# A change to a kernel

A Trainium2 kernel in raw Bass. Each change is traced through the code before it is run; then its result is given, and at the end why.

## The inputs

From the reference program:

~~~python
D_MODEL = 1024
BATCH = 1
SEQ = 1024
DEPTH = 1
RET_HEADS = 4
RET_HEAD_DIM = D_MODEL // 2 // RET_HEADS
RET_WIDTH = RET_HEADS * RET_HEAD_DIM
RET_CHUNK = 128
DN_HEADS = 4
DN_HEAD_DIM = D_MODEL // 2 // DN_HEADS
DN_WIDTH = DN_HEADS * DN_HEAD_DIM
DN_CHUNK = 64
CONV_WIDTH = 4
ROPE_THETA = 10000.0
N_GROUPS = 4
EXPERTS_PER_GROUP = 8
N_EXPERTS = N_GROUPS * EXPERTS_PER_GROUP
TOP_K = 2
D_EXPERT = D_MODEL // 2
N_MOD = 6
NORM_EPS = 1e-6
IN_COLS = 4 * RET_WIDTH + 4 * DN_WIDTH + 2 * DN_HEADS
GRID_W = 64
NA_HEAD_DIM = 64
NA_WIDTH = D_MODEL // 2
NA_HEADS = NA_WIDTH // NA_HEAD_DIM
NA_KH = 8
NA_KW = 16
GLA_HEADS = 4
GLA_VAL_WIDTH = D_MODEL - NA_WIDTH
GLA_DV = GLA_VAL_WIDTH // GLA_HEADS
GLA_DK = GLA_DV // 2
GLA_KEY_WIDTH = GLA_HEADS * GLA_DK
GLA_GATE_RANK = 16
GLA_GATE_NORM = 16.0
GLA_CHUNK = 64
D_MIX = NA_WIDTH + GLA_VAL_WIDTH
D_FF = 4 * D_MODEL
D_IN = sum(IN_SPLITS)
EPS = 1e-6
_drawn_inputs = setup_inputs
def setup_inputs(seed=0):
    out = dict(first_inputs(seed))
    for name, value in second_inputs(seed + 1).items():
        if name != "x":
            out[name + "_2"] = value
    return out
def setup_inputs(seed=0):
    import zlib
    import numpy as np
    out = dict(_drawn_inputs(seed))
    spreads = {}
    factors = {'dn_norm_w': 3.976,
     'norm2_w': 2.831,
     'b_group': 3.707,
     'b_expert': 5.624,
     'final_norm_w': 4.217,
     'ln_mix_g_2': 3.141,
     'na_rpb_2': 143.125,
     'gla_gate_bias_fwd_2': 4.309,
     'gla_gate_bias_bwd_2': 4.503,
     'gla_norm_g_2': 20.675,
     'ln_ff_g_2': 10.845,
     'ln_final_g_2': 21.625}
    for name, (base, spread) in spreads.items():
        noise = np.random.default_rng([zlib.crc32(name.encode()), seed]).standard_normal(out[name].shape)
        drawn = base * np.exp(spread * noise) if base else spread * noise
        out[name] = __import__('jax').numpy.asarray(drawn.astype(out[name].dtype))
    for name, factor in factors.items():
        out[name] = (out[name] * factor).astype(out[name].dtype)
    return out
~~~

## The kernel

This version passes the check below. Parts that the changes do not touch are left out, as marked.

~~~python
import itertools
import math
from collections import namedtuple
from contextlib import ExitStack
import numpy as np
import concourse.bass as bass
from concourse import mybir
F32 = mybir.dt.float32
I32 = mybir.dt.int32
U32 = mybir.dt.uint32
ALU = mybir.AluOpType
ACT = mybir.ActivationFunctionType
AX = mybir.AxisListType
ds = bass.ds
P = 128
T = 1024
D = 1024
NT = T // P
NK = D // P
BANK = 512
# ... lines 21 to 25 left out
DC = 64
GROUPS, PER_GROUP = 4, 8
NE = GROUPS * PER_GROUP
DE = D // 2
FULLS = 2 * T // (P // 2 + 1)
BLOCKS = FULLS + NE // 2
# ... lines 32 to 40 left out
KB = 1024
MAP_BASE, MAP_END = 16512, 212800
KEPT = 6 * P + 2 + 8 + W
EARLY_AT, TABLES_AT, A_AT, N_AT, U_AT = 3584, 11136, 11904, 11904 + 32 * KB, 11904 + 64 * KB
# ... lines 45 to 78 left out
        m.inc = (sem, step)
# ... lines 80 to 83 left out
    def up(self):
        self.made += 1
        return Mark(self.sem, self.made * self.step, self.step)
# ... lines 87 to 90 left out
class Program:
# ... lines 92 to 94 left out
        self.V, self.A, self.G = self.flag("vector_order"), self.flag("scalar_order"), self.flag("gpsimd_order")
        self.barrier = Signal(nc.alloc_semaphore("barrier"), "barrier")
# ... lines 97 to 121 left out
    def meet(self, sync=True, behind=False):
        nc = self.nc
        engines = (nc.tensor, nc.vector, nc.scalar, nc.gpsimd) + ((nc.sync,) if sync else ())
        for engine in engines:
            m = self.barrier.up()
            engine.drain().then_inc(*m.inc)
        for engine in engines if sync else engines + (nc.sync,) * behind:
            engine.wait_ge(*m)
# ... lines 130 to 138 left out
def wide(ap, axis, n):
    shape = list(ap.shape)
    shape.insert(axis, n)
    return ap.unsqueeze(axis).broadcast_to(shape)
# ... lines 143 to 160 left out
def spread(dram, n, parts=P):
# ... lines 162 to 164 left out
def transposes(k, bank, src, n=4):
    for h in range(n):
        t = k.nc.tensor.transpose(bank[:, h * P:(h + 1) * P], src[:, h * P:(h + 1) * P], k.c("ident"))
# ... lines 168 to 172 left out
    g.tensor_tensor(ss, ss, k.c("minus_half")[:, 0:ss.shape[1]], ALU.pow).then_inc(*done.up().inc)
# ... lines 174 to 227 left out
def front_bank(k, ph, step, pair):
    first = ((0, 2), (6, 4))[ph % 2][step % 2]
    return k.bank[first + pair]
def front_early_load(k, s, b, h, n):
    src = k.io["w_ada"][n * P:(n + 1) * P, 0:2 * D].rearrange("r (j h c) -> r j h c", j=2, h=2)[:, :, h, :]
    k.nc.sync.dma_start(b.early[h][n // 2][:, n % 2, :, :], src).then_inc(*front_early_piece(s, h, n)[0].up().inc)
def front_bias_load(k, s, b, rest):
    sy = k.nc.sync
# ... lines 236 to 244 left out
    sy, n = k.nc.sync, q % RING
# ... lines 246 to 253 left out
def front_x_load(k, s, b, i, n=1):
    rows = k.io["x"][i * P:(i + n) * P, :].rearrange("(m p) c -> p m c", p=P)
    k.nc.sync.dma_start(b.x[:, i:i + n, :], rows).then_inc(*front_x_got(s, i).up().inc)
def front_w_load(k, s, b, ph, role, eng):
    got, (kh, nh) = (s.w_11, s.w_21, s.w_12, s.w_22)[role], ((0, 0), (1, 0), (0, 1), (1, 1))[role]
# ... lines 259 to 265 left out
    at = ph * BANK + nh * 2 * P
    cols = k.io["w_in"][kh * BANK:(kh + 1) * BANK, at:at + 2 * P].rearrange("(k p) c -> p k c", p=P)
    eng.dma_start(front_blocks(b, ph)[role][:, :, :], cols).then_inc(*got.up().inc)
def front_sync(k, s, b, kept, early, cols, mod_rows):
    sy, io = k.nc.sync, k.io
# ... lines 271 to 330 left out
def front_early_vector(k, s, b, h):
    v = k.nc.vector
    part = b.acc[:, h * D:(h + 1) * D].rearrange("p (j c) -> p j c", j=2)
    for q in range(NK):
        got, landed = front_early_piece(s, h, q)
# ... lines 336 to 340 left out
    v, V, f = k.nc.vector, k.V, slice(4 * h, 4 * h + 4)
# ... lines 342 to 357 left out
    m, at = 4 * th + 2 * pair, ph * BANK + nh * 2 * P
# ... lines 359 to 362 left out
    v, before = k.nc.vector, {1: 0, 4: 3, 5: 2}[step]
# ... lines 364 to 386 left out
    v, V = k.nc.vector, k.V
# ... lines 388 to 436 left out
        src = k.bank[front_turn_banks(i)[1]][:, (f - 4) * P:(f - 3) * P]
# ... lines 438 to 442 left out
        src = k.bank[front_turn_banks(i)[0]][:, f * P:(f + 1) * P]
# ... lines 444 to 492 left out
        at = h * D + n * P
# ... lines 494 to 517 left out
def keep_warm(k, n, bank=0):
    for _ in range(n):
        k.nc.tensor.matmul(k.bank[bank][:, :], k.c("ones"), k.kept[:, 0:BANK], start=True, stop=True)
# ... lines 521 to 582 left out
    for at, bank in (((2 * D, 5), (2 * D + BANK, 6), (5 * D, 7)), ((5 * D + BANK, 4),))[n]:
        pe.matmul(k.bank[bank][:, :], k.c("ones"), b.acc[:, at:at + BANK], start=True, stop=True).then_inc(*s.rest_made.up().inc)
def rotary_vector(k, s, b):
    v, V = k.nc.vector, k.V
    two_pi = 2.0 * np.pi
    parts, rest = [], two_pi
# ... lines 589 to 593 left out
    ang, cnt, red = b.ang[:, :, :], b.cnt[:, :, :], b.red[:, :, :]
# ... lines 595 to 605 left out
        src = ang
# ... lines 607 to 623 left out
    at = lambda name, kb, n: [k.at(f"r_{name}{j}", front_at(kb) + j * n * 4, P, n) for j in range(2)]
# ... lines 625 to 638 left out
    k.meet(sync=False, behind=True)
    k.retire(s)
def retention_sync(k, s, rpb_rows, conv_s, conv_b):
    sy = k.nc.sync
# ... lines 643 to 687 left out
    v, V = k.nc.vector, k.V
    gamma = [1.0 - 2.0 ** (-5.0 - h) for h in range(RH)]
    bank = k.bank[3 * n:3 * n + 3]
# ... lines 691 to 758 left out
    bank = k.bank[3 * n:3 * n + 3]
# ... lines 760 to 772 left out
        src = bank[2][:, :].rearrange("p (h t) -> p h t", h=RH)
# ... lines 774 to 777 left out
    bank = k.bank[3 * n:3 * n + 3]
# ... lines 779 to 815 left out
    cols = w[:, col0 + n * P:col0 + (n + 1) * P].rearrange("(k p) c -> p k c", p=P)
# ... lines 817 to 844 left out
    sy, io = k.nc.sync, k.io
# ... lines 846 to 851 left out
    sy, io = k.nc.sync, k.io
# ... lines 853 to 880 left out
        src = bass.AP(rpb_rows.tensor, rpb_rows.offset + h * (2 * KH - 1) * W * RW + W - 1, [[RW - 1, W], [W * RW, 2 * KH - 1], [1, W]])
# ... lines 882 to 890 left out
def thin_side(h, rows):
    return slice(h * P // 2, h * P // 2 + rows)
# ... lines 893 to 911 left out
def delta_gates_turn(k, s, b):
    pe = k.nc.tensor
    for m in range(NT):
        side = thin_side(m // 4, 2 * RH)
# ... lines 916 to 937 left out
def delta_conv_scalar(k, s, b, dtok, d):
    a, A = k.nc.scalar, k.A
    for h in range(2):
        side = thin_side(h, 2 * RH)
# ... lines 942 to 981 left out
    v, V = k.nc.vector, k.V
# ... lines 983 to 1027 left out
def delta_conv_gpsimd(k, s, b, dtok, z, d, ahead):
# ... lines 1029 to 1033 left out
    for j in range(12):
        rows = dtok[:, :, j * P:(j + 1) * P]
# ... lines 1036 to 1061 left out
STREAMS = 4
# ... lines 1063 to 1071 left out
def delta_begin(k, hT, dtok, z, d, deltaT):
    unit = lambda name, at: k.at(name, at, P, BANK)[:, :]
    places = [hT[:, f, h * BANK:(h + 1) * BANK] for f in range(NK) for h in range(2)] + [unit(f"d_wide{n}", front_at(48 + 2 * n)) for n in range(10 * STREAMS - 2 * NK)]
    tiles = [DeltaTile(*places[10 * n:10 * n + 10], k.at(f"d_ss{n}", front_at(101.75) + 32 * n, P, RH)[:, :]) for n in range(STREAMS)]
# ... lines 1076 to 1080 left out
def delta(k, dtok, z, d, deltaT, res_s, res_b, ahead):
    one, tiles, state = ahead.one, ahead.tiles, ahead.state
# ... lines 1083 to 1099 left out
    v, V = k.nc.vector, k.V
    bank = delta_banks(k, n)
# ... lines 1102 to 1129 left out
        v.scalar_tensor_tensor(heads(U), heads(b.dec), -1.0, wide(k.c("ident"), 1, RH), ALU.mult, ALU.add).then_inc(*mu.inc)
# ... lines 1131 to 1133 left out
        v.scalar_tensor_tensor(heads(X), heads(bank[0][:, :]), -1.0, wide(k.c("ident"), 1, RH), ALU.mult, ALU.add).then_inc(*mx.inc)
# ... lines 1135 to 1167 left out
    bank = delta_banks(k, n)
# ... lines 1169 to 1200 left out
        src = bank[0][:, :].rearrange("p (h t) -> p h t", h=RH)
# ... lines 1202 to 1240 left out
    bank = delta_banks(k, n)
# ... lines 1242 to 1328 left out
    sy = k.nc.sync
    for h, (got, tiles) in enumerate(((s.w_got_0, (0, 1, 2)), (s.w_got_1, (2, 3, 4, 5)))):
# ... lines 1331 to 1342 left out
    sy = k.nc.sync
    for n, got in enumerate((s.x_got_0, s.x_got_1, s.x_got_2, s.x_got_3)):
# ... lines 1345 to 1355 left out
def residual_tensor(k, s, b, retT, deltaT, hT, route_s, route_w):
# ... lines 1357 to 1366 left out
            t.then_inc(*s.out_made.up().inc)
        if m:
            residual_turn(k, s, b, m - 1)
# ... lines 1370 to 1377 stand in the diff
    pe, at = k.nc.tensor, 4 + 2 * (m % 2)
    pe.wait_ge(*s.xn_ready(m + 1))
    if m >= 2:
        pe.wait_ge(*s.half_0_out(4 * (m - 1)))
    transposes(k, k.bank[at], b.xn[m % 2][:, 0:BANK]).then_inc(*s.turned_0.up().inc)
    if m >= 2:
        pe.wait_ge(*s.half_1_out(4 * (m - 1)))
    transposes(k, k.bank[at + 1], b.xn[m % 2][:, BANK:]).then_inc(*s.turned_1.up().inc)
def residual_vector(k, s, b, hT, affine):
    v = k.nc.vector
    for m in range(NT + 1):
# ... lines 1389 to 1395 left out
        if m:
            v.wait_ge(*s.turned_1(m))
            for f in range(4, NK):
                src = k.bank[5 + 2 * ((m - 1) % 2)][:, (f - 4) * P:(f - 3) * P]
                v.tensor_scalar(hT[:, f, (m - 1) * P:m * P], src, affine[:, 2, f:f + 1], affine[:, 3, f:f + 1], ALU.mult, ALU.add).then_inc(*s.half_1_out.up().inc)
# ... lines 1401 to 1412 left out
def residual_scalar(k, s, b, hT, affine):
    a = k.nc.scalar
    for m in range(NT + 1):
        if m < NT:
# ... lines 1417 to 1421 left out
            a.activation(xn, x, ACT.Square, scale=D ** -0.5, accum_out=ss).then_inc(*s.squared.up().inc)
            a.wait_ge(*s.squared(m + 1))
            a.wait_ge(*s.rstd(m + 1))
            a.activation(xn, x, ACT.Copy, scale=ss).then_inc(*s.xn_ready.up().inc)
        if m:
            a.wait_ge(*s.turned_0(m))
# ... lines 1428 to 1435 stand in the diff
        RouteWeights(k.at("route_w", front_at(82), P, NK, NL), k.at("route_b", front_at(84), P, NL))
def route_load(k, s, b):
    sy, io = k.nc.sync, k.io
    sy.dma_start(b.w[:, :, 0:GROUPS], io["w_group"].rearrange("(k p) c -> p k c", p=P)).then_inc(*s.w_group_loaded.up().inc)
    sy.dma_start(b.w[:, :, GROUPS:], io["w_expert"].rearrange("(k p) c -> p k c", p=P)).then_inc(*s.w_expert_loaded.up().inc)
# ... lines 1441 to 1453 stand in the diff
    known = route_vector(k, s, loads, b, gates, where, tokens, experts)
    k.meet(sync=False)
    k.retire(s)
    return known
def packed(k, stage, at):
    def area(name, *shape, dt=F32):
        nonlocal at
        at += -at % 32
        made = k.at(f"{stage}_{name}", at, P, *shape, dt=dt)
# ... lines 1463 to 1491 stand in the diff
                pe.wait_ge(*s.places_ready(n // 4 + 1))
            t = pe.matmul(k.bank[3][:, 0:BLOCKS], b.hp[:, n, j, :], b.hb[:, n, j, :], start=n + j == 0, stop=n + j == NT)
# ... lines 1494 to 1504 stand in the diff
    a.activation(b.a2[:, :], b.a2[:, :], ACT.Exp).then_inc(*s.ratio_exp.up().inc)
# ... lines 1506 to 1511 stand in the diff
    v.tensor_tensor(picked, lg[:, :, GROUPS:].rearrange("p m (g e) -> p m g e", g=GROUPS), wide(b.eq[:, :, 0:GROUPS], 3, PER_GROUP), ALU.mult).then_inc(*V.up().inc)
    v.wait_ge(*V.now())
    v.tensor_reduce(b.sel[:, :, :], picked.rearrange("p m g e -> p m e g"), AX.X, ALU.add).then_inc(*V.up().inc)
    v.tensor_scalar(a2, ixf[:, :, 0:1].squeeze(2), float(PER_GROUP), None, ALU.mult).then_inc(*V.up().inc)
    v.wait_ge(*V.now())
    for n in range(NT):
        v.max(top[:, n, :], b.sel[:, n, :]).then_inc(*V.up().inc)
    v.wait_ge(*V.now())
    for n in range(NT):
        v.max_index(ix[:, n, :], top[:, n, :], b.sel[:, n, :]).then_inc(*V.up().inc)
    v.wait_ge(*V.now())
    v.tensor_copy(ixf[:, :, 0:2], ix[:, :, 0:2]).then_inc(*V.up().inc)
    v.wait_ge(*V.now())
    v.tensor_tensor(ixf[:, :, 0:2], ixf[:, :, 0:2], wide(a2, 2, 2), ALU.add).then_inc(*V.up().inc)
    v.wait_ge(*V.now())
    v.tensor_tensor(a2, top[:, :, 1:2].squeeze(2), top[:, :, 0:1].squeeze(2), ALU.subtract).then_inc(*s.ratio_ready.up().inc)
    v.wait_ge(*s.ratio_exp(1))
    v.scalar_tensor_tensor(a3, a2, 1.0, a1, ALU.add, ALU.mult).then_inc(*V.up().inc)
    v.wait_ge(*V.now())
    v.reciprocal(gates[:, :, 0:1].squeeze(2), a3).then_inc(*V.up().inc)
    v.wait_ge(*V.now())
    v.tensor_tensor(gates[:, :, 1:2].squeeze(2), gates[:, :, 0:1].squeeze(2), a2, ALU.mult).then_inc(*V.up().inc)
    for j in range(2):
        v.tensor_tensor(b.hot[:, j], wide(k.c("row")[:, 0:NE], 1, NT), ixf[:, :, j:j + 1].broadcast_to([P, NT, NE]), ALU.is_equal).then_inc(*V.up().inc)
    v.wait_ge(*V.now())
    v.tensor_tensor(b.both[:, :, :], b.hot[:, 0], b.hot[:, 1], ALU.add).then_inc(*V.up().inc)
    v.memset(b.earlier[:, 0, :], 0.0).then_inc(*V.up().inc)
    for n in range(NT):
        v.wait_ge(*V.now())
        m = s.chosen_ready.up() if n == NT - 1 else V.up()
        v.tensor_tensor(b.earlier[:, n + 1, :], b.earlier[:, n, :], b.both[:, n, :], ALU.add).then_inc(*m.inc)
    known = route_blocks_vector(k, s, b, experts)
    route_places_vector(k, s, b, where)
    for h in range(2):
        m = slice(4 * h, 4 * h + 4)
        hb, row = b.hb[:, m].rearrange("p m j c -> p (m j) c"), k.c("row")
        v.tensor_tensor(hb, wide(row[:, 0:BLOCKS], 1, 8), wide(b.blk_of[:, m].rearrange("p m j -> p (m j)"), 2, BLOCKS), ALU.is_equal).then_inc(*V.up().inc)
# ... lines 1549 to 1557 stand in the diff
    v, V = k.nc.vector, k.V
    lg, gp, top, ix, ixf = b.lg, b.gp, b.top, b.ix, b.ixf
# ... lines 1560 to 1568 stand in the diff
    v.wait_ge(*V.now())
    for n in range(NT):
        v.max(top[:, n, :], gp[:, n, :]).then_inc(*V.up().inc)
    v.wait_ge(*V.now())
    for n in range(NT):
        v.max_index(ix[:, n, :], top[:, n, :], gp[:, n, :]).then_inc(*V.up().inc)
    v.wait_ge(*V.now())
    v.tensor_copy(ixf[:, :, 0:1], ix[:, :, 0:1]).then_inc(*V.up().inc)
    v.tensor_tensor(gp[:, :, 0:GROUPS], gp[:, :, 0:GROUPS], top[:, :, 0:1].broadcast_to([P, NT, GROUPS]), ALU.subtract).then_inc(*s.group_shifted.up().inc)
    v.wait_ge(*s.group_exp(1))
    v.tensor_reduce(b.a1[:, :], gp[:, :, 0:GROUPS], AX.X, ALU.add).then_inc(*V.up().inc)
    v.tensor_tensor(b.eq[:, :, 0:GROUPS], wide(k.c("row")[:, 0:GROUPS], 1, NT), ixf[:, :, 0:1].broadcast_to([P, NT, GROUPS]), ALU.is_equal).then_inc(*V.up().inc)
def route_blocks_vector(k, s, b, experts):
    v, V = k.nc.vector, k.V
    rows, row = k.bank[2][:, 0:NE], k.c("row")
    v.wait_ge(*s.ranks_made(1))
    v.tensor_scalar(b.low[:, :], rows, -float(P // 2), None, ALU.add).then_inc(*V.up().inc)
    v.memset(b.upto0[:, :, 0:16], 0.0).then_inc(*V.up().inc)
    v.memset(b.upto1[:, :, 0:16], 0.0).then_inc(*V.up().inc)
    v.wait_ge(*V.now())
    v.tensor_tensor(b.cnt[:, :, :], b.low[:, :].unsqueeze(2).broadcast_to([P, NE, NT]), wide(k.c("steps"), 1, NE), ALU.is_gt).then_inc(*V.up().inc)
# ... lines 1590 to 1600 left out
        src, dst = ((b.upto0, b.upto1), (b.upto1, b.upto0))[n % 2]
# ... lines 1602 to 1606 left out
    v.tensor_scalar(b.blk[:, 0:2, :], total, k.c("token")[:, 0:1], None, ALU.is_le).then_inc(*V.up().inc)
# ... lines 1608 to 1610 left out
    v.tensor_scalar(b.ef[:, 0:FULLS], k.c("ident")[:, 0:FULLS], b.left[:, 0:1], None, ALU.mult).then_inc(*V.up().inc)
    v.tensor_scalar(b.ef[:, FULLS:], k.c("ident")[:, 0:NE], b.left[:, 1:2], None, ALU.mult).then_inc(*s.counts_ready.up().inc)
# ... lines 1613 to 1630 left out
def route_places_vector(k, s, b, where):
    v, V = k.nc.vector, k.V
    ranks = k.bank[1][:, 0:NT * NE].rearrange("p (m e) -> p m e", m=NT)
    in_full, in_half, place = b.lines[:, 0, :], b.lines[:, 1, :], b.place[:, :, :]
# ... lines 1635 to 1664 left out
SAME = 15
def experts_units():
# ... lines 1667 to 1670 left out
    units, load = [], 0
    for column, pair in order:
# ... lines 1673 to 1675 left out
UNITS = experts_units()
UNIT_OF_LOAD = [u for u, (_, loads, _) in enumerate(UNITS) for _ in loads]
def experts_pass(k, scale, shift, tokens, experts, known, xn, ys, indices, begin_next):
# ... lines 1679 to 1684 left out
    s = k.on("idx_ready up_made half_0_turned hid_turned half_1_turned down_made silu_ready hidT_out half_0_out y_out_a hid_ready half_1_out y_out_v",
# ... lines 1686 to 1688 left out
    experts_gpsimd(k, s, b, tokens, experts, xn, indices)
    experts_tensor(k, s, b, experts)
    experts_scalar(k, s, b, experts, scale, shift, ys)
    experts_vector(k, s, b, experts, scale, shift)
    k.nc.sync.wait_ge(*s.down_made(BLOCKS))
# ... lines 1694 to 1700 stand in the diff
def used_blocks(engine, experts):
    at = FULLS + NE
    return [engine.value_load(experts[0:1, at + n:at + n + 1], min_val=0, max_val=(NE, NE, 2 * NE)[n]) for n in range(3)]
def group_used(used, at):
    column, _, pair = UNITS[min(at, BLOCKS - 1)]
    return used[2] > (2 * (column - FULLS) if pair else max(2 * (column - 2), 0))
def unit_used(used, unit):
    column, _, pair = unit
    return used[1] > 2 * (column - FULLS) if pair else used[0] > column
def experts_loaded(s):
    return (s.up_loaded_0, s.up_loaded_1, s.up_loaded_2), (s.gate_loaded_0, s.gate_loaded_1, s.gate_loaded_2), (s.down_loaded_0, s.down_loaded_1, s.down_loaded_2)
def experts_sync(k, s, b, experts, known):
    sy = k.nc.sync
# ... lines 1714 to 1716 left out
    for n in range(SETS):
        for got in experts_loaded(s):
            sy.wait_ge(*got[n].now())
def experts_load_group(k, s, b, experts, used, at):
    sy = k.nc.sync
# ... lines 1722 to 1727 left out
    with sy.Else():
        first = UNITS[at][1][0]
        for got in experts_loaded(s):
            for n in range(SETS):
                before, after = (len([x for x in loads if x % SETS == n]) for loads in (range(first), range(first, len(UNIT_OF_LOAD))))
                if before:
                    sy.wait_ge(*got[n](before))
                sy.sem_inc(got[n].sem, 16 * after)
def experts_load(k, s, b, experts, used, u):
    sy, io = k.nc.sync, k.io
    up, gate, down = experts_loaded(s)
    column, loads, pair = UNITS[u]
    there = unit_used(used, UNITS[u])
    if not pair and 1 < column < SAME:
        there = sy.value_load(experts[0:1, KNOWN + column - 1:KNOWN + column], min_val=0, max_val=1) > 0
    tables = [2 * column - FULLS + h if pair else column for h in range(len(loads))]
    which = [sy.value_load(experts[0:1, table:table + 1], min_val=0, max_val=NE - 1) for table in tables]
    for load, e in zip(loads, which):
        n = load % SETS
        if load >= SETS:
            sy.wait_ge(*s.up_made(4 * (UNIT_OF_LOAD[load - SETS] + 1)))
            sy.wait_ge(*up[n](load // SETS))
# ... lines 1750 to 1757 stand in the diff
        if load >= SETS:
            sy.wait_ge(*s.down_made(UNIT_OF_LOAD[load - SETS] + 1))
            sy.wait_ge(*down[n](load // SETS))
        rows = io["w2"][ds(e, 1)].squeeze(0).rearrange("(k p) f -> p k f", p=P)
        sy.dma_start(b.w2[n][:, :, :], rows, cond=there, bounds_check="skip_entire_dma").then_inc(*down[n].up().inc)
def experts_rows_got(s):
    return (s.rows_got_0, s.rows_got_1, s.rows_got_2, s.rows_got_3, s.rows_got_4, s.rows_got_5)
def experts_gpsimd(k, s, b, tokens, experts, xn, indices):
    g = k.nc.gpsimd
    g.tensor_copy(b.idx[:, :, 0:1].squeeze(2), tokens[:, :]).then_inc(*s.idx_ready.up().inc)
    g.wait_ge(*s.idx_ready(1))
    for at in range(ROWS_AHEAD):
# ... lines 1770 to 1773 left out
def experts_gather(k, s, b, xn, at):
    g, n = k.nc.gpsimd, at % ROWS_AHEAD
    got, column = experts_rows_got(s)[n], UNITS[at][0] if at < BLOCKS else BLOCKS
    if at >= ROWS_AHEAD:
# ... lines 1778 to 1784 stand in the diff
    if at == BLOCKS - 1:
        experts_gather(k, s, b, xn, BLOCKS)
        experts_gathers_done(k, s, BLOCKS + 1)
# ... lines 1788 to 1793 left out
def experts_gathers_done(k, s, issued):
    for n, got in enumerate(experts_rows_got(s)):
        k.nc.gpsimd.wait_ge(*got(len(range(n, issued, ROWS_AHEAD))))
# ... lines 1797 to 1800 left out
        t = k.nc.tensor.transpose(k.bank[half][:, q * P:(q + 1) * P], b.rows[at % ROWS_AHEAD][:, f:f + D - NK + 1:NK], k.c("ident"))
# ... lines 1802 to 1805 left out
def experts_blocks(engine, used, work, skip, rest, at=0):
# ... lines 1807 to 1816 left out
    with engine.Else():
        rest(at, BLOCKS - at)
def experts_matmul(pe, out, xT, weights, start, stop):
    if len(weights) == 1:
        return pe.matmul(out, xT, weights[0], start=start, stop=stop)
    for h, w in enumerate(weights):
        tokens = slice(h * P // 2, (h + 1) * P // 2)
        t = pe.matmul(out[tokens, :], xT[:, tokens], w, start=start, stop=stop)
    return t
def experts_tensor(k, s, b, experts):
# ... lines 1827 to 1833 stand in the diff
    def work(at):
        n, loads = at % 2, UNITS[at][1]
        sets = [load % SETS for load in loads]
        for load in loads:
            pe.wait_ge(*up[load % SETS](load // SETS + 1))
        pe.wait_ge(*s.half_0_out(4 * (at + 1)))
        pe.wait_ge(*s.half_1_out(4 * (at + 1)))
        for part in range(2):
            cols = slice(part * HALF, (part + 1) * HALF)
            for j, w in enumerate((b.w1, b.w3)):
                if part == 0 and j:
                    for load in loads:
                        pe.wait_ge(*gate[load % SETS](load // SETS + 1))
# ... lines 1847 to 1862 left out
        for load in loads:
# ... lines 1864 to 1895 left out
        dst, src = b.xsT[n][:, f, :], k.bank[half][:, q * P:(q + 1) * P]
# ... lines 1897 to 1982 left out
RANK = 16
# ... lines 1984 to 1991 left out
def mix_signals(k):
    return k.on("x_summed squared_1 rstd_1 x_normed squared_2 rstd_2 xn_ready turned_0 turned_1 half_0_out half_1_out projected r_out qk_out v_out idx_ready eps_added",
                "x_got_0 x_got_1 x_got_2 x_got_3 x_stored_0 x_stored_1 x_stored_2 x_stored_3 w_got_0 w_got_1 w_got_2 norm_got", "y0_got_0 y1_got_0 y0_got_1 y1_got_1", way="_mix")
# ... lines 1995 to 1998 left out
def mix_x_load(k, s, b, x_dram, i):
    queue = k.nc.sync if i < 4 else k.nc.scalar
    queue.dma_start(b.x[i % 4][:, :], x_dram[i * P:(i + 1) * P, :]).then_inc(*mix_x_got(s)[i % 4].up().inc)
def mix_load(k, s, b, j):
# ... lines 2003 to 2011 stand in the diff
    for j in (1, 2):
        mix_load(k, s, b, j)
    for i in (2, 3):
        mix_x_load(k, s, b, x_dram, i)
def mix(k, s, b, x_dram, x_out, y_rows):
    mix_sync(k, s, b, x_dram)
    mix_gpsimd(k, s, b, y_rows)
# ... lines 2019 to 2021 left out
def mix_indices(k, s, b):
    g = k.nc.gpsimd
    for i in range(NT):
        for j in range(2):
            g.tensor_copy(b.idx[2 * i + j][:, :], b.where[:, i, j:j + 1]).then_inc(*s.idx_ready.up().inc)
def mix_gather(k, s, b, y_rows, i):
    g, n = k.nc.gpsimd, i % 2
    got = ((s.y0_got_0, s.y1_got_0), (s.y0_got_1, s.y1_got_1))[n]
    if i >= 2:
        g.wait_ge(*s.x_summed(i - 1))
    for j in range(2):
        g.wait_ge(*s.idx_ready(2 * i + j + 1))
        if i >= 2:
            g.wait_ge(*got[j](i // 2))
        g.indirect_dma_start(out=b.y[n][j][:, :], out_offset=None, in_=y_rows[:, :],
# ... lines 2037 to 2044 stand in the diff
        g.wait_ge(*s.squared_2(i + 1))
        inverse_root(k, b.ss[:, 4 * i + 1:4 * i + 2], s.eps_added, s.rstd_2)
# ... lines 2047 to 2053 stand in the diff
    for i in range(NT):
        if i + 2 < NT:
            mix_vector_rows(k, s, b, i + 2)
        for j, (done, cols) in enumerate(((s.qk_out, slice(0, BANK)), (s.v_out, slice(BANK, 2 * BANK)))):
# ... lines 2058 to 2063 left out
def mix_vector_rows(k, s, b, i):
    v, V, n = k.nc.vector, k.V, i % 2
    y0, y1, x, gt = b.y[n][0][:, :], b.y[n][1][:, :], b.x[i % 4][:, :], b.gates[:, i, :]
    got = ((s.y0_got_0, s.y1_got_0), (s.y0_got_1, s.y1_got_1))[n]
    v.wait_ge(*got[0](i // 2 + 1))
# ... lines 2069 to 2071 left out
    v.wait_ge(*got[1](i // 2 + 1))
# ... lines 2073 to 2075 left out
    m = V.up()
    v.tensor_tensor(y0, y0, b.gate2[:, :], ALU.mult).then_inc(*m.inc)
    v.wait_ge(*m)
    v.wait_ge(*mix_x_got(s)[i % 4](i // 4 + 1))
# ... lines 2080 to 2085 stand in the diff
    v = k.nc.vector
    v.wait_ge(*s.turned_1(i + 1))
    for q in range(4):
# ... lines 2089 to 2094 stand in the diff
    for i in range(NT):
        if i + 2 < NT:
            mix_scalar_rows(k, s, b, x_dram, x_out, i + 2)
# ... lines 2098 to 2103 left out
def mix_scalar_rows(k, s, b, x_dram, x_out, i):
# ... lines 2105 to 2112 left out
    a.activation(xn, x, ACT.Square, scale=D ** -0.5, accum_out=b.ss[:, 4 * i:4 * i + 1]).then_inc(*s.squared_1.up().inc)
    a.wait_ge(*s.x_normed(i + 1))
    a.wait_ge(*s.squared_1(i + 1))
    a.dma_start(x_out[i * P:(i + 1) * P, :], x).then_inc(*mix_x_stored(s)[i % 4].up().inc)
    a.activation(xn, x, ACT.Square, scale=D ** -0.5, accum_out=b.ss[:, 4 * i + 1:4 * i + 2]).then_inc(*s.squared_2.up().inc)
    a.wait_ge(*s.squared_2(i + 1))
    a.wait_ge(*s.rstd_2(i + 1))
    a.activation(xn, x, ACT.Copy, scale=b.ss[:, 4 * i + 1:4 * i + 2]).then_inc(*s.xn_ready.up().inc)
def mix_scalar_turned(k, s, b, i):
    a = k.nc.scalar
    a.wait_ge(*s.turned_0(i + 1))
# ... lines 2124 to 2129 stand in the diff
        if i == 0:
            mix_turn(k, s, b, 1)
        if i + 2 < NT:
            mix_turn(k, s, b, i + 2)
def mix_turn(k, s, b, i):
    pe = k.nc.tensor
    pe.wait_ge(*s.xn_ready(i + 1))
    if i:
        pe.wait_ge(*s.half_0_out(4 * i))
        pe.wait_ge(*s.half_1_out(4 * i))
    transposes(k, k.bank[6], b.xn[i % 2][:, 0:BANK]).then_inc(*s.turned_0.up().inc)
    transposes(k, k.bank[7], b.xn[i % 2][:, BANK:]).then_inc(*s.turned_1.up().inc)
def mix_project(k, s, b, i):
    pe = k.nc.tensor
    pe.wait_ge(*s.half_0_out(4 * (i + 1)))
    pe.wait_ge(*s.half_1_out(4 * (i + 1)))
    for j, at in enumerate(CHUNKS):
# ... lines 2147 to 2161 left out
    sy, io = k.nc.sync, k.io
# ... lines 2163 to 2170 left out
def decay(k, s, b, mix_s, nT):
# ... lines 2172 to 2178 left out
    for h in range(2):
        side = thin_side(h, 2 * RANK)
# ... lines 2181 to 2187 left out
    for m in range(NT):
        bank = k.bank[(m + 2) % 6]
# ... lines 2190 to 2192 left out
        side = thin_side(m // 4, 2 * RANK)
# ... lines 2194 to 2213 left out
    at = lambda name, kb, *shape: k.at(f"g_{name}{n}", U_AT + 112 * KB + n * (10 * KB + 64) + kb * KB, P, *shape)
# ... lines 2215 to 2252 left out
    sy, io = k.nc.sync, k.io
# ... lines 2254 to 2256 left out
    for at in range(4):
        if at >= 2:
            sy.wait_ge(*d.unit_made(NT + 4 * (at - 1)))
        cols = io["w_in_2"][:, at * 2 * P:(at + 1) * 2 * P].rearrange("(k p) c -> p k c", p=P)
# ... lines 2261 to 2264 left out
    for lo, n, src in ((0, NT, near.val_even[W:P, 0:NT, :]), (W, NT - 1, near.val_even[0:W, 1:NT, :])):
# ... lines 2266 to 2270 left out
        bank = k.bank[6 + u % 2]
# ... lines 2272 to 2308 left out
    v, V = k.nc.vector, k.V
    bank = k.bank[3 * n:3 * n + 3]
# ... lines 2311 to 2375 left out
    bank = k.bank[3 * n:3 * n + 3]
# ... lines 2377 to 2420 left out
def gla_tensor(k, s, b, qkvr, la, n):
    pe = k.nc.tensor
    bank = k.bank[3 * n:3 * n + 3]
# ... lines 2424 to 2427 left out
    for r in range(NT):
# ... lines 2429 to 2459 left out
        for p in range(2):
            cols = slice(p * 2 * DV, (p + 1) * 2 * DV)
            for q in range(2):
                rows = slice(q * DC, (q + 1) * DC)
# ... lines 2464 to 2469 left out
        for j, q in enumerate(gla_halves(n)):
            rows = slice(q * DC, (q + 1) * DC)
# ... lines 2472 to 2507 left out
        at = slice(i * W, (i + 1) * W)
# ... lines 2509 to 2520 left out
    v, V, sc, st = k.nc.vector, k.V, b.sc[n], b.st[n]
# ... lines 2522 to 2551 left out
    pe, bank = k.nc.tensor, k.bank[n]
# ... lines 2553 to 2586 left out
    for m, got in enumerate(out_x_got(s)):
# ... lines 2588 to 2602 left out
    pe, at = k.nc.tensor, out_turn_banks(m)
# ... lines 2604 to 2628 left out
        src = k.bank[out_turn_banks(m) + 1][:, (f - 4) * P:(f - 3) * P]
# ... lines 2630 to 2634 left out
        src = k.bank[out_turn_banks(m)][:, f * P:(f + 1) * P]
# ... lines 2636 to 2639 left out
    for got in out_x_got(s):
# ... lines 2641 to 2653 left out
    a, x, xn, ss = k.nc.scalar, b.x[m][:, :], b.xn[m % 2][:, :], b.ss[:, m:m + 1]
# ... lines 2655 to 2657 left out
    a.activation(xn, x, ACT.Square, scale=D ** -0.5, accum_out=ss).then_inc(*s.squared.up().inc)
    a.wait_ge(*s.squared(m + 1))
    a.wait_ge(*s.rstd(m + 1))
    a.activation(xn, x, ACT.Copy, scale=ss).then_inc(*s.xn_ready.up().inc)
# ... lines 2662 to 2707 left out
def mlp_load(k, s, b, ph, role):
    sy, q = k.nc.sync, (ph - 1) // 2
# ... lines 2710 to 2716 left out
        src = k.io["w_out_2"][kh * BANK:(kh + 1) * BANK, nh * BANK:(nh + 1) * BANK]
# ... lines 2718 to 2721 left out
    got = (s.w_got_0, s.w_got_1, s.w_got_2, s.w_got_3)[role]
# ... lines 2723 to 2744 left out
def mlp_operands(b, hT, ph):
# ... lines 2746 to 2749 left out
    tokens = (quadrant(xT, 0, 0), quadrant(xT, 1, 0), sums[1], sums[0], quadrant(xT, 0, 1), s4, quadrant(xT, 1, 1))
    return tokens, (b11, b21, e2, e1, b12, b22, b21)
TURN_AFTER = {(0, 6, 0): (0, 1), (0, 6, 1): (2,), (0, 6, 2): (3,), (1, 0, 1): (4,), (1, 0, 2): (5,), (1, 0, 3): (6,), (1, 1, 0): (7,)}
def mlp_tensor(k, s, b, out_s, out_b):
    pe = k.nc.tensor
    for ph in range(PHASES):
        tokens, weights = mlp_operands(b, out_b.hT, ph)
# ... lines 2757 to 2926 left out
def build(nc, io, out):
    with ExitStack() as ctx:
# ... lines 2929 to 2933 left out
        kept, early = k.at("consts", 0, P, KEPT), k.at("early_consts", EARLY_AT, P, ends[-1] - KEPT)
# ... lines 2935 to 2937 left out
        dram = lambda name, *shape: nc.dram_tensor(name, list(shape), F32, kind="Internal").ap()
        xn_rows, y_rows = dram("xn_rows", T, D), dram("y_rows", BLOCKS * P, D)
        x_rows = [dram(f"x_rows{n}", T, D) for n in range(2)]
# ... lines 2941 to 2944 left out
        where, tokens = k.at("where", TABLES_AT + 192, P, NT, 2, dt=U32), k.at("tokens", TABLES_AT + 256, P, BLOCKS + 1, dt=U32)
# ... lines 2946 to 2957 left out
        delta_conv(k, conv_s, conv_b, hT, dtok, z, d, rpb_rows, bias_rows, zero, y_rows, ahead)
        res_s = residual_signals(k)
        delta(k, dtok, z, d, deltaT, res_s, res_b, ahead)
        route_s, route_w = route_loads(k)
        residual(k, res_s, res_b, retT, deltaT, hT, affine, x_rows[0], xn_rows, route_s, route_w)
        known = route(k, route_s, route_w, hT, gates, where, tokens, experts)
# ... lines 2964 to 2970 stand in the diff
        decay(k, decay_s, decay_b, mix_s, mix_b.nT)
        near_s = gla(k, mix_s, mix_b, decay_s, decay_b, bias_rows, near)
        k.retire(mix_s + decay_s + experts_s)
        out_s, out_b = out_signals(k), out_areas(k, near, mix_b.qkvr, cols)
# ... lines 2975 to 2977 left out
        out_sync(k, out_s, out_b, x_rows[1])
# ... lines 2979 to 3011 left out
~~~

## The check

Each version is built for the chip and then run in the instruction-level simulator with its race detector on. The run must end, and the outputs must be finite and agree with the reference within bounds. A version can fail by a data race, a semaphore race, a deadlock, NaN or inf, wrong values, a read of memory that it has not written, or a refusal by the build. The simulator fills memory that was never written with NaN and refuses most reads of bytes that still belong to an earlier tile.

## Change 1, to the kernel above

~~~diff
--- before.py
+++ after.py
@@ -1370,8 +1370,8 @@
     pe.wait_ge(*route_s.w_group_loaded(1))
     pe.wait_ge(*route_s.w_expert_loaded(1))
     pe.wait_ge(*s.rows_gated(2 * (NT - 1)))
-    pe.wait_ge(*s.half_0_out(16))
-    pe.wait_ge(*s.half_1_out(16))
+    pe.wait_ge(*s.half_0_out(4 * (NT - 2)))
+    pe.wait_ge(*s.half_1_out(4 * (NT - 2)))
     route_project(k, route_w.w, hT, 0)
     residual_turn(k, s, b, NT - 1)
 def residual_turn(k, s, b, m):
@@ -1428,8 +1428,9 @@
             for f in range(4):
                 src = k.bank[4 + 2 * ((m - 1) % 2)][:, f * P:(f + 1) * P]
                 a.activation(hT[:, f, (m - 1) * P:m * P], src, ACT.Identity, scale=affine[:, 2, f:f + 1], bias=affine[:, 3, f:f + 1]).then_inc(*s.half_0_out.up().inc)
-Route = namedtuple("Route", "wr br lg eq gp top ix ixf sel hot both a1 a2 a3 earlier cnt low left upto0 upto1 first lines whole blk ef place w2 row_of blk_of parts hp hb pos lT fresh")
+Route = namedtuple("Route", "wr br lg eq gp top ix ixf sel hot both a1 a2 a3 earlier cnt low left upto0 upto1 first lines whole blk ef place w2 row_of blk_of parts hp hb pos lT fresh below")
 NL = GROUPS + NE
+NO_TOKEN = 4 * T
 RouteWeights = namedtuple("RouteWeights", "w b")
 def route_loads(k):
     return k.on("", "w_group_loaded w_expert_loaded b_group_loaded b_expert_loaded", way="_route"), \
@@ -1441,13 +1442,13 @@
     sy.dma_start(b.b[:, 0:GROUPS], spread(io["b_group"], GROUPS)).then_inc(*s.b_group_loaded.up().inc)
     sy.dma_start(b.b[:, GROUPS:], spread(io["b_expert"], NE)).then_inc(*s.b_expert_loaded.up().inc)
 def route(k, loads, weights, h2T, gates, where, tokens, experts):
-    early, late, wait = packed(k, "route", N_AT), packed(k, "route", N_AT + 144 * KB), packed(k, "route", N_AT + 32 * KB)
+    early, late, wait = packed(k, "route", N_AT), packed(k, "route", N_AT + 144 * KB), packed(k, "route", A_AT)
     b = Route(weights.w, weights.b, early("logits", NT, NL), early("eq", NT, NE), early("gp", NT, 8), early("top", NT, 8), early("ix", NT, 8, dt=U32),
               early("ixf", NT, 8), early("sel", NT, PER_GROUP), late("hot", 2, NT, NE), early("both", NT, NE), late("a1", NT), late("a2", NT), late("a3", NT),
               early("earlier", NT + 1, NE), early("cnt", NE, NT), early("low", NE), early("left", NE), early("upto0", 2, NE + 16), early("upto1", 2, NE + 16),
               late("first", 2, NE), late("lines", 2, NE), late("whole", NE), early("blk", FULLS + NE, NE), early("ef", FULLS + NE), late("place", NT, NE),
               late("w2", NT, NE), late("row_of", NT, 2), late("blk_of", NT, 2), late("parts", 2, NT, 2, dt=U32), wait("hp", NT, 2, P), wait("hb", NT, 2, BLOCKS),
-              late("pos", NT, 2), early("lT", T), early("fresh", SAME - 1))
+              late("pos", NT, 2), early("lT", BANK), early("fresh", SAME - 1), late("below", NT))
     s = k.on("columns_made columns_out logits_made group_shifted group_exp ratio_ready ratio_exp chosen_ready ranks_made counts_ready counts_laid places_ready places_read")
     route_tensor(k, s, b, h2T)
     route_scalar(k, s, b)
@@ -1463,29 +1464,36 @@
         at += 4 * math.prod(shape)
         return made
     return area
-def route_project(k, w, h2T, h):
+ROUTE_SIDES = ((0, 1, 2, 6), (3, 4, 5, 7))
+def route_project(k, w, h2T, late):
+    cols = slice(3 * P, BANK) if late else slice(0, 3 * P)
     for f in range(NK):
-        t = k.nc.tensor.matmul(k.bank[h][thin_side(h, NL), :], w[:, f, :], h2T[:, f, h * BANK:(h + 1) * BANK], start=f == 0, stop=f == NK - 1)
+        for h, tiles in enumerate(ROUTE_SIDES):
+            at = tiles[3 if late else 0] * P
+            rows = h2T[:, f, at:at + cols.stop - cols.start]
+            t = k.nc.tensor.matmul(k.bank[h][thin_side(h, NL), cols], w[:, f, :], rows, start=f == 0, stop=f == NK - 1)
     return t
 def route_tensor(k, s, b, h2T):
     pe = k.nc.tensor
     route_project(k, b.wr, h2T, 1).then_inc(*s.columns_made.up().inc)
-    for m in range(NT):
-        side = thin_side(m // 4, NL)
-        pe.wait_ge(*s.columns_out(m // 4 + 1))
-        t = pe.transpose(k.bank[(2, 6)[m // 4]][:, m * NL:(m + 1) * NL], b.lT[side, m * P:(m + 1) * P], k.c("ident")[side, side])
+    for late in range(2):
+        for h in range(2):
+            side = thin_side(h, NL)
+            pe.wait_ge(*s.columns_out(2 * late + h + 1))
+            for n in (3,) if late else range(3):
+                t = pe.transpose(k.bank[(2, 6)[h]][:, n * NL:(n + 1) * NL], b.lT[side, n * P:(n + 1) * P], k.c("ident")[side, side])
     t.then_inc(*s.logits_made.up().inc)
     pe.wait_ge(*s.ratio_ready(1))
-    keep_warm(k, 3, 7)
+    keep_warm(k, 2, 7)
     pe.wait_ge(*s.chosen_ready(1))
     flat = lambda ap: ap.rearrange("p m e -> p (m e)")
     pe.matmul(k.bank[1][:, 0:NT * NE], k.c("before"), flat(b.both[:, :, :]), start=True, stop=False)
     pe.matmul(k.bank[1][:, 0:NT * NE], k.c("ones"), flat(b.earlier[:, 0:NT, :]), start=False, stop=True)
     pe.matmul(k.bank[2][:, 0:NE], k.c("ones"), b.earlier[:, NT, :], start=True, stop=True).then_inc(*s.ranks_made.up().inc)
-    keep_warm(k, 8, 7)
+    keep_warm(k, 4, 7)
     pe.wait_ge(*s.counts_ready(1))
     pe.matmul(k.bank[5][:, 0:FULLS + NE], k.c("ones"), b.ef[:, :], start=True, stop=True).then_inc(*s.counts_laid.up().inc)
-    keep_warm(k, 10, 7)
+    keep_warm(k, 7, 7)
     for n in range(NT):
         for j in range(2):
             if n % 4 == j == 0:
@@ -1494,11 +1502,12 @@
     t.then_inc(*s.places_read.up().inc)
 def route_scalar(k, s, b):
     a = k.nc.scalar
-    for h in range(2):
-        side = thin_side(h, NL)
-        if h:
+    for cols in (slice(0, 3 * P), slice(3 * P, BANK)):
+        if cols.start:
             a.wait_ge(*s.columns_made(1))
-        a.activation(b.lT[side, h * BANK:(h + 1) * BANK], k.bank[h][side, :], ACT.Copy).then_inc(*s.columns_out.up().inc)
+        for h in range(2):
+            side = thin_side(h, NL)
+            a.activation(b.lT[side, cols], k.bank[h][side, cols], ACT.Copy).then_inc(*s.columns_out.up().inc)
     a.wait_ge(*s.group_shifted(1))
     a.activation(b.gp[:, :, 0:GROUPS], b.gp[:, :, 0:GROUPS], ACT.Exp).then_inc(*s.group_exp.up().inc)
     a.wait_ge(*s.ratio_ready(1))
@@ -1506,6 +1515,7 @@
 def route_vector(k, s, loads, b, gates, where, tokens, experts):
     v, V = k.nc.vector, k.V
     lg, gp, top, ix, ixf, a1, a2, a3 = b.lg, b.gp, b.top, b.ix, b.ixf, b.a1[:, :], b.a2[:, :], b.a3[:, :]
+    v.tensor_scalar(b.below[:, :], k.c("token"), -float(NO_TOKEN), None, ALU.add).then_inc(*V.up().inc)
     route_groups_vector(k, s, loads, b)
     v.wait_ge(*V.now())
     picked = b.both[:, :, :].rearrange("p m (g e) -> p m g e", g=GROUPS)
@@ -1549,9 +1559,9 @@
         v.tensor_tensor(b.hp[:, m].rearrange("p m j c -> p (m j) c"), wide(row, 1, 8), wide(b.row_of[:, m].rearrange("p m j -> p (m j)"), 2, P), ALU.is_equal).then_inc(*V.up().inc)
         v.wait_ge(*V.now())
         hb = b.hb[:, m].rearrange("p m j c -> p m (j c)")
-        v.tensor_tensor(hb, hb, wide(k.c("token")[:, m], 2, 2 * BLOCKS), ALU.mult).then_inc(*s.places_ready.up().inc)
+        v.tensor_tensor(hb, hb, wide(b.below[:, m], 2, 2 * BLOCKS), ALU.mult).then_inc(*s.places_ready.up().inc)
     v.wait_ge(*s.places_read(1))
-    v.tensor_copy(tokens[:, 0:BLOCKS], k.bank[3][:, 0:BLOCKS]).then_inc(*V.up().inc)
+    v.tensor_scalar(tokens[:, 0:BLOCKS], k.bank[3][:, 0:BLOCKS], float(NO_TOKEN), None, ALU.add).then_inc(*V.up().inc)
     v.memset(tokens[:, BLOCKS:], 0).then_inc(*V.up().inc)
     return known
 def route_groups_vector(k, s, loads, b):
@@ -1560,9 +1570,10 @@
     v.wait_ge(*s.logits_made(1))
     v.wait_ge(*loads.b_group_loaded(1))
     v.wait_ge(*loads.b_expert_loaded(1))
-    for h in range(2):
-        src = k.bank[(2, 6)[h]][:, 4 * h * NL:4 * (h + 1) * NL].rearrange("p (m e) -> p m e", e=NL)
-        v.tensor_tensor(lg[:, 4 * h:4 * h + 4, :], src, wide(b.br[:, :], 1, 4), ALU.add).then_inc(*V.up().inc)
+    for h, tiles in enumerate(ROUTE_SIDES):
+        src = k.bank[(2, 6)[h]][:, 0:4 * NL].rearrange("p (m e) -> p m e", e=NL)
+        v.tensor_tensor(lg[:, tiles[0]:tiles[2] + 1, :], src[:, 0:3], wide(b.br[:, :], 1, 3), ALU.add).then_inc(*V.up().inc)
+        v.tensor_tensor(lg[:, tiles[3]:tiles[3] + 1, :], src[:, 3:4], wide(b.br[:, :], 1, 1), ALU.add).then_inc(*V.up().inc)
     v.memset(gp[:, :, :], NEG).then_inc(*V.up().inc)
     v.wait_ge(*V.now())
     v.tensor_copy(gp[:, :, 0:GROUPS], lg[:, :, 0:GROUPS]).then_inc(*V.up().inc)
@@ -1694,7 +1705,7 @@
     k.nc.sync.wait_ge(*s.y_out_a(BLOCKS))
     k.nc.sync.wait_ge(*s.y_out_v(BLOCKS))
     begin_next()
-    k.meet()
+    k.meet(sync=False, behind=True)
     for signal, step in ((s.half_0_turned, 1), (s.half_1_turned, 1), (s.half_0_out, 4), (s.half_1_out, 4)):
         signal.made = signal.base + step * (BLOCKS + 1)
     return s
@@ -1750,8 +1761,6 @@
             sy.wait_ge(*gate[n](load // SETS))
         rows = lambda w: io[w][ds(e, 1)].squeeze(0).rearrange("(p k) f -> p k f", p=P)
         sy.dma_start(b.w1[n][:, :, :], rows("w1"), cond=there, bounds_check="skip_entire_dma").then_inc(*up[n].up().inc)
-        if load == 0:
-            sy.wait_ge(*experts_rows_got(s)[0](1))
         sy.dma_start(b.w3[n][:, :, :], rows("w3"), cond=there, bounds_check="skip_entire_dma").then_inc(*gate[n].up().inc)
     for load, e in zip(loads, which):
         n = load % SETS
@@ -1778,7 +1787,7 @@
         g.wait_ge(*s.half_1_turned(at - ROWS_AHEAD + 1))
         g.wait_ge(*got(at // ROWS_AHEAD))
     g.indirect_dma_start(out=b.rows[n][:, :], out_offset=None, in_=xn[:, :],
-                         in_offset=bass.IndirectOffsetOnAxis(ap=b.idx[:, column, 0:1], axis=0)).then_inc(*got.up().inc)
+                         in_offset=bass.IndirectOffsetOnAxis(ap=b.idx[:, column, 0:1], axis=0), bounds_check=T - 1, oob_is_err=False).then_inc(*got.up().inc)
 def experts_gather_group(k, s, b, xn, used, at):
     g = k.nc.gpsimd
     experts_gather(k, s, b, xn, at)
@@ -1827,7 +1836,7 @@
     pe = k.nc.tensor
     (up, gate, down), got = experts_loaded(s), experts_rows_got(s)
     used = used_blocks(pe, experts)
-    keep_warm(k, 8, 6)
+    keep_warm(k, 5, 6)
     pe.wait_ge(*got[0](1))
     for half in range(2):
         experts_turn(k, s, b, 0, half)
@@ -2003,9 +2012,14 @@
     at = CHUNKS[j]
     cols = k.io["w_in_2"][:, (3 + at) * BANK:(4 + at) * BANK].rearrange("(k p) c -> p k c", p=P)
     k.nc.sync.dma_start(b.w[at][:, :, :], cols).then_inc(*(s.w_got_0, s.w_got_1, s.w_got_2)[j].up().inc)
-def mix_prefetch(k, s, b, x_dram):
+def mix_first_loads(k, s, b, x_dram):
     mix_x_load(k, s, b, x_dram, 0)
     k.nc.sync.dma_start(b.norm_w[:, :], spread(k.io["final_norm_w"], D)).then_inc(*s.norm_got.up().inc)
+def mix_begin(k, s, b, x_dram, y_rows):
+    for i in range(2):
+        mix_gather(k, s, b, y_rows, i)
+    for got in (s.y0_got_0, s.y1_got_0):
+        k.nc.sync.wait_ge(*got(1))
     mix_load(k, s, b, 0)
     mix_x_load(k, s, b, x_dram, 1)
 def mix_sync(k, s, b, x_dram):
@@ -2037,8 +2051,6 @@
                              in_offset=bass.IndirectOffsetOnAxis(ap=b.idx[2 * i + j][:, 0:1], axis=0)).then_inc(*got[j].up().inc)
 def mix_gpsimd(k, s, b, y_rows):
     g = k.nc.gpsimd
-    for i in range(2):
-        mix_gather(k, s, b, y_rows, i)
     for i in range(NT):
         g.wait_ge(*s.squared_1(i + 1))
         inverse_root(k, b.ss[:, 4 * i:4 * i + 1], s.eps_added, s.rstd_1)
@@ -2047,7 +2059,6 @@
         if i + 2 < NT:
             mix_gather(k, s, b, y_rows, i + 2)
 def mix_vector(k, s, b):
-    k.nc.vector.wait_ge(*s.norm_got(1))
     mix_vector_rows(k, s, b, 0)
     mix_vector_turned(k, s, b, 0)
     mix_vector_rows(k, s, b, 1)
@@ -2080,6 +2091,8 @@
     m = s.x_summed.up()
     v.tensor_tensor(x, x, y0, ALU.add).then_inc(*m.inc)
     v.wait_ge(*m)
+    if i == 0:
+        v.wait_ge(*s.norm_got(1))
     v.wait_ge(*s.rstd_1(i + 1))
     v.scalar_tensor_tensor(x, x, b.ss[:, 4 * i:4 * i + 1], b.norm_w[:, :], ALU.mult, ALU.mult).then_inc(*s.x_normed.up().inc)
 def mix_vector_turned(k, s, b, i):
@@ -2089,6 +2102,7 @@
         f = 4 + q
         v.tensor_scalar(b.nT[:, f, i * P:(i + 1) * P], k.bank[7][:, q * P:(q + 1) * P], b.cols[:, 2, f:f + 1], None, ALU.mult).then_inc(*s.half_1_out.up().inc)
 def mix_scalar(k, s, b, x_dram, x_out):
+    k.nc.scalar.activation(b.ss[:, 2:3], k.c("minus_half")[:, 0:1], ACT.Square).then_inc(*k.A.up().inc)
     mix_scalar_rows(k, s, b, x_dram, x_out, 0)
     mix_scalar_turned(k, s, b, 0)
     mix_scalar_rows(k, s, b, x_dram, x_out, 1)
@@ -2124,6 +2138,8 @@
     for f in range(4):
         a.activation(b.nT[:, f, i * P:(i + 1) * P], k.bank[6][:, f * P:(f + 1) * P], ACT.Identity, scale=b.cols[:, 2, f:f + 1]).then_inc(*s.half_0_out.up().inc)
 def mix_tensor(k, s, b):
+    k.nc.tensor.wait_ge(*s.x_normed(1))
+    keep_warm(k, 2, 5)
     mix_turn(k, s, b, 0)
     for i in range(NT):
         mix_project(k, s, b, i)
@@ -2964,7 +2980,8 @@
         k.retire(route_s)
         mix_s, mix_b, decay_s, decay_b = mix_signals(k), mix_areas(k, cols, gates, where, gate2), decay_signals(k), decay_areas(k)
         experts_s = experts_pass(k, affine_rows[:, 0, :], affine_rows[:, 1, :], tokens, experts, known, xn_rows, y_rows,
-                                 lambda: mix_indices(k, mix_s, mix_b), lambda: mix_prefetch(k, mix_s, mix_b, x_rows[0]))
+                                 lambda: mix_indices(k, mix_s, mix_b), lambda: mix_first_loads(k, mix_s, mix_b, x_rows[0]))
+        mix_begin(k, mix_s, mix_b, x_rows[0], y_rows)
         decay_prefetch(k, decay_s, decay_b)
         near = near_areas(k)
         mix(k, mix_s, mix_b, x_rows[0], x_rows[1], y_rows)
~~~

### Trace

1. Hunks in order.
- `residual_tensor`: waits on `half_0_out`, `half_1_out` go from 16 to 24.
- `Route` gains `below`; `NO_TOKEN = 4096`.
- `route`: `hp`, `hb` move to `A_AT`; `lT` shrinks to [P, 512]; `below` is [P, 8].
- `route_project`: tiles (0,1,2,6) to bank 0, (3,4,5,7) to bank 1; early columns 0:384, late 384:512.
- `route_tensor`: four `columns_out` waits; transposes into banks 2 and 6; fewer warm-ups.
- `route_scalar`: four copies out of banks 0 and 1.
- `route_vector`: `below`, `hb` product, `tokens` plus 4096.
- `route_groups_vector`: new tile mapping into `lg`.
- `experts_pass`: `meet(sync=False, behind=True)`.
- `experts_load`: the `rows_got` wait removed.
- `experts_gather`: `bounds_check=T - 1, oob_is_err=False`.
- `experts_tensor`: fewer warm-ups.
- `mix_first_loads`, `mix_begin`; the first two gathers leave `mix_gpsimd`.
- `norm_got` wait moved; a dummy Square into `b.ss[:, 2:3]`; warm-ups into bank 5.
- `build` calls the new functions.

2. Early projection. It reads `hT` tiles 0..2 and 3..5. Each tile gives four increments per half, so 24 covers tiles 0..5. The wait matches the reads. Tiles 6 and 7 are read only in the late call.

3. PSUM groups. Side 0 is partitions 0:36 of bank 0, side 1 is partitions 64:100 of bank 1. The late `start=f == 0` clears the written-bits of the bank, by the Trainium skill's page "PSUM — Partial Sum Buffer", but leaves data, and the early group has already ended. Does ScalarE read a bank while TensorE writes it? The late matmuls write banks 0 and 1, columns 384:512. ScalarE's first two copies read columns 0:384 of the same banks and partitions. `cols.start` is 0 there, so `a.wait_ge(*s.columns_made(1))` is skipped. `route_tensor` opens with `route_project(k, b.wr, h2T, 1)` and no wait on `columns_out`. The same page states that disjoint columns of one bank and quadrant still collide. In the old code the unwaited copy read bank 0 while TensorE wrote bank 1. Now both engines touch both banks.

4. Could a line outside these two functions order the pair? The late projection reads tile 7 with no wait of its own, and the copy of bank 0 has none for the early projection, so something between `residual` and `route` releases both engines; that line is left out. Whatever stands there precedes both the early copies and the late matmuls, since both are the first instructions that `route_tensor` and `route_scalar` issue. It cannot put one after the other. The sixteen late matmuls alternate banks 0 and 1 while the two copies run, unordered. This is a PSUM bank conflict, found on the printed lines.

5. Transposes. Wait values are 1, 2, 3, 4 for (late, h) = (0,0), (0,1), (1,0), (1,1), and ScalarE increments in that order. Tile n of side h lands at columns 36n:36n+36, up to 144. `logits_made` rides on the last transpose. VectorE maps `src[:, 0:3]` to `lg[:, 0:3]` or `lg[:, 3:6]`, and `src[:, 3:4]` to tile 6 or 7, agreeing with `ROUTE_SIDES`. The `lT` copies cover both column ranges of each side before their reads.

6. Moved areas. `hp` takes 8·2·128·4 = 8192 bytes. `FULLS` = 2048 // 65 = 31, `BLOCKS` = 47, so `hb` takes 8·2·47·4 = 3008 bytes; both fit in the 32 KiB from `A_AT` to `N_AT`. What else lives at `A_AT` is left out. If it is `hT`, the late projection ends before `logits_made`, which VectorE awaits before it writes `hb` or `hp`.

7. `below`. It is written first in `route_vector`, and `v.wait_ge(*V.now())` follows before the product. `k.c("token")[:, m]` was sliced up to column 8, which fits [P, 8]; the constant's declared width is left out. A filled place gives (token − 4096) + 4096 = token, exact in fp32. An empty place gives 0 + 4096, beyond `bounds_check` 1023. Column `BLOCKS` stays 0 through the memset.

8. Skipped gather rows. With `oob_is_err=False`, empty places are evidently meant to be skipped; what then stands in those partitions, the Trainium skill does not say. If they are untouched, `b.rows[n]` for at = 0..5 holds earlier bytes under another name in those partitions, and the transpose at line 1801 reads all 128 rows. That would be a read of stale or never written bytes wherever an early block is not full. The layout of `b.rows` and any fill are left out. This stays a possible fault, later than step 4.

9. Removed `rows_got_0` wait on the sync queue. The `w3` load writes `b.w3[n]` and reads DRAM, not `b.rows`. `known` gates the start in `experts_sync`, in left-out lines. GpSimdE and TensorE keep their own waits on that semaphore.

10. The meet after the experts. Four engines drain and increment; sync waits for the same mark through `behind`. Sync no longer joins, but `begin_next()` now issues only the `x[0]` and `norm_w` loads, after the `down_made`, `y_out_a` and `y_out_v` waits. `mix_load(0)` and the `x[1]` load move behind the meet. Whether completion of the `y_rows` stores is awaited before the meet lies in left-out lines; the gathers still follow the meet on GpSimdE, as before.

11. `mix_begin`. Gathers 0 and 1 increment the four `y*_got_*` semaphores once each. Sync waits `got(1)` on the slot-0 pair; gather 2 waits `x_summed(1)` and `got[j](1)` before the next increment. `x_summed(1)` needs only `x[0]` and gather 0, so nothing orders sync's wait before the increments of gather 2 directly; gather 2 follows `squared_2(1)` on GpSimdE, still without sync in the chain. A wait for 16 could be met at 32 in principle, a possible semaphore complaint, far later.

12. Small mix changes. `norm_got(1)` is now awaited just before the first read of `b.norm_w`. `b.ss` column 2 is outside the printed uses 4i and 4i+1; columns used at left-out lines are unknown. The warm-ups write bank 5 after the meet; `mix_turn` uses banks 6 and 7, and later TensorE writes follow in program order.

13. Weighing. No new operand looks illegal for its engine. The first fault in program order is the unordered pair of steps 3 and 4: ScalarE reads of banks 0 and 1 against TensorE writes into the same bank and quadrants, with no semaphore between them on any schedule. The stale rows of step 8 rank second and would come first only if the conflict were tracked by bytes alone. The wait of step 11 ranks third. The forecast is a data race at the start of `route`.

Verdict before the run: it fails with a data race (chance of passing: 22 in 100).

### Result

The version failed with a data race.

~~~text
PsumBankConflict: PSUM bank conflict (core 0): PE WRITE(bank0) and the earlier Activation READ(bank0) both use PSUM bank 0, partitions 0-31, and nothing orders them: the earlier instruction is Activation instruction #375 and engine PE is only synchronized with Activation instructions through #374.
Prior Instruction I-6196 : ACT Activation wait:S[barrier]>=24 out=[dt.float32@route_lT_1_6127_set:[[512, 36], [1, 384]]] in=[dt.float32@bank0_set:[[512, 36], [1, 384]], 0, 1, 0] func=ActivationFunctionType.Copy  update:S[turned_odd_ret_5]++1
Current Instruction I-6130 :  PE Matmult wait:S[barrier]>=24 out=[dt.float32@bank0_set+384:[[512, 36], [1, 128]]] in=[dt.float32@hT_1_52_set+768:[[8192, 128], [1, 128]], dt.float32@route_w_1_5546_set:[[288, 128], [1, 36]]] start_tensor_calc=True stop_tensor_calc=False tile_size=(128, 64) tile_position=(0, 0) 
~~~

## Trying a fix

Steps 3 and 4 found it: PE I-6130 writes `bank0` from column 384, tile 6 (`hT` +768), while ACT I-6196, instruction #375, reads columns 0:384; PE knows Activation only through #374. The late projection must wait for both early copies, `columns_out(2)`, which covers bank 1 too.

~~~diff
--- before.py
+++ after.py
@@ -1476,4 +1476,5 @@
 def route_tensor(k, s, b, h2T):
     pe = k.nc.tensor
+    pe.wait_ge(*s.columns_out(2))
     route_project(k, b.wr, h2T, 1).then_inc(*s.columns_made.up().inc)
     for late in range(2):
~~~

The first two copies wait for nothing from `route_tensor`, so `columns_out` reaches 2 without a cycle; the late copies still wait for `columns_made(1)`. Both banks are then ordered in both directions, and no count or area changes. The main risk left is hidden behind this fault: partly filled gather rows under `bounds_check`, followed by the moved `hp` and `hb` and the looser meet, all resting on left-out lines. Chance of passing: 72 in 100.

The patched version passed the check.

The patched version passed in the check; it was not run on a chip. `pe.wait_ge(*s.columns_out(2))` cures the conflict, and the change's other hunks stay, though none was tested alone. It gives up the overlap of the late matmuls with the early copies. "The late projection must wait for both early copies" is too strong: late columns in banks other than 0 and 1 would also separate the engines.

## Why change 1 failed

The rule comes from the Trainium skill's page "PSUM — Partial Sum Buffer": two engines may not touch one bank and quadrant at once, even on disjoint columns, so the accesses need an order. In the passing kernel the copy of bank 0 was unwaited too, but the late projection wrote bank 1 alone, and that bank was read behind `columns_made(1)`.

By that page a chip would be harmed where the accesses overlap in time: `PSUM_COLLISION`, status 1004, and mostly wrong data for the reader (not run).

The trace in hindsight. Steps 3 and 4 decided it, and both hold. Step 4 rested on a left-out line for what releases the engines; the message bears it out, as both instructions wait on `S[barrier]>=24`. Steps 6, 7, 8, 9, 10 and 12 leaned on left-out lines, and step 11's "needs only `x[0]` and gather 0" did so without saying it. Step 11's doubt is settled: an increment is safe when it is ordered after the increments that the wait counted, and gather 2 waits for `got[j](1)` before it adds its own. The patched version keeps the skipped gather rows of step 8 unchanged, so they do not fail this check; that settles nothing about the chip.

To carry over. When a change splits one PSUM bank by columns into an early and a late matmul group, check that the copy of the early columns is ordered with the late matmuls; otherwise the late group must write another bank or other quadrants. A barrier that precedes both does not order them, and disjoint columns of one bank and quadrant still conflict.
